# A change to a kernel

A Trainium2 kernel in Tile. Each change is traced through the code before it is run; then its result is given, and at the end why.

## The inputs

From the reference program:

~~~python
D_MODEL = 2048
BATCH = 1
SEQ = 256
DEPTH = 1
D_MIX = D_MODEL
ATTN_WIDTH = D_MIX // 2
HGRN_WIDTH = D_MIX - ATTN_WIDTH
ATTN_HEAD_DIM = 128
N_ATTN_HEADS = ATTN_WIDTH // ATTN_HEAD_DIM
HGRN_HEAD_DIM = 128
N_HGRN_HEADS = HGRN_WIDTH // HGRN_HEAD_DIM
IN_COLS = 3 * ATTN_WIDTH + 4 * HGRN_WIDTH
MOBA_BLOCK = 256
MOBA_TOPK = 3
MOBA_Q_BLOCK = 64
HGRN_CHUNK = 64
N_GROUPS = 4
EXPERTS_PER_GROUP = 4
N_EXPERTS = N_GROUPS * EXPERTS_PER_GROUP
TOPK_IN_GROUP = 2
D_EXPERT = D_MODEL // 2
RMS_EPS = 1e-6
kernel_name = "hymba_moba_hgrn2_hmoe_block"
_drawn_inputs = setup_inputs
def setup_inputs(seed: int = 0) -> dict:
    key = jax.random.key(seed)
    ks = jax.random.split(key, 16)
    f32 = jnp.float32
    def nrm(k, shape, scale):
        return jax.random.normal(k, shape, f32) * scale
    return {
        "x": nrm(ks[0], (BATCH, SEQ, D_MODEL), 1.0),
        "norm_mix_g": 1.0 + nrm(ks[1], (DEPTH, D_MODEL), 0.02),
        "w_in": nrm(ks[2], (DEPTH, D_MODEL, IN_COLS), D_MODEL ** -0.5),
        "hgrn_lb_logits": nrm(ks[3], (DEPTH + 1, HGRN_WIDTH), 0.5),
        "hgrn_out_norm_g": 1.0 + nrm(ks[4], (DEPTH, HGRN_HEAD_DIM), 0.02),
        "w_out": nrm(ks[5], (DEPTH, D_MIX, D_MODEL), D_MIX ** -0.5),
        "norm_ffn_g": 1.0 + nrm(ks[6], (DEPTH, D_MODEL), 0.02),
        "w_group_router": nrm(ks[7], (DEPTH, D_MODEL, N_GROUPS), D_MODEL ** -0.5),
        "b_group_router": nrm(ks[8], (DEPTH, N_GROUPS), 0.01),
        "w_expert_router": nrm(ks[9], (DEPTH, N_GROUPS, D_MODEL, EXPERTS_PER_GROUP), D_MODEL ** -0.5),
        "b_expert_router": nrm(ks[10], (DEPTH, N_GROUPS, EXPERTS_PER_GROUP), 0.01),
        "w_gate": nrm(ks[11], (DEPTH, N_EXPERTS, D_MODEL, D_EXPERT), D_MODEL ** -0.5),
        "w_up": nrm(ks[12], (DEPTH, N_EXPERTS, D_MODEL, D_EXPERT), D_MODEL ** -0.5),
        "w_down": nrm(ks[13], (DEPTH, N_EXPERTS, D_EXPERT, D_MODEL), D_EXPERT ** -0.5),
        "final_norm_g": 1.0 + nrm(ks[14], (D_MODEL,), 0.02),
    }
def setup_inputs(seed=0):
    import zlib
    import numpy as np
    out = dict(_drawn_inputs(seed))
    spreads = {}
    factors = {'hgrn_out_norm_g': 3.393,
     'b_group_router': 6.41,
     'b_expert_router': 21.365,
     'final_norm_g': 7.759,
     'norm_ffn_g': 4.038}
    for name, (base, spread) in spreads.items():
        noise = np.random.default_rng([zlib.crc32(name.encode()), seed]).standard_normal(out[name].shape)
        drawn = base * np.exp(spread * noise) if base else spread * noise
        out[name] = __import__('jax').numpy.asarray(drawn.astype(out[name].dtype))
    for name, factor in factors.items():
        out[name] = (out[name] * factor).astype(out[name].dtype)
    return out
~~~

## The kernel

This version passes the check below. Parts that the changes do not touch are left out, as marked.

~~~python
from collections import deque
from contextlib import ExitStack
import concourse.bass as bass
import concourse.tile as tile
from concourse import mybir
from concourse.bass import ds
from concourse._compat import with_exitstack
F32 = mybir.dt.float32
F32R = mybir.dt.float32r
BF16 = mybir.dt.bfloat16
I32 = mybir.dt.int32
U8 = mybir.dt.uint8
AF = mybir.ActivationFunctionType
ALU = mybir.AluOpType
AX = mybir.AxisListType
PSUM = bass.MemoryType.PSUM
P = 128
T = 256
NT = 2
D = 2048
NC = D // P
H = 8
DH = 128
NG = 4
NE = 16
DE = 1024
CAP = 64
EPS = 1e-6
SCALE = DH ** -0.5
FAR = 1000.0
LEVELS = (1, 2, 4, 8, 16, 32, 64)
# ... lines 32 to 39 left out
):
    nc = tc.nc
    mm = nc.tensor.matmul
    V = nc.vector
    S = nc.scalar
    cst = ctx.enter_context(tc.tile_pool(name="cst", bufs=1, side="left"))
    xpool = ctx.enter_context(tc.tile_pool(name="xpool", bufs=1, side="left"))
    cm = tc.alloc_tile_pool(name="cm", bufs=1, side="right")
    arena = ctx.enter_context(tc.tile_pool(name="arena", bufs=1, side="left"))
    pm = tc.alloc_tile_pool(name="pm", bufs=1, space=PSUM)
    def area(s, shape, dtype=F32, name="ar"):
        return arena.tile(shape, dtype, name=name, tag=f"a{s}")
    def pair(s, name):
        t = area(s, [P, 2, 1024], name=name)
        return t[:, 0], t[:, 1]
    def pbig():
        return pm.tile([P, 1024], F32, name="pp", tag="pp", bufs=2)
    def psmall():
        return pm.tile([P, 512], F32, name="pw", tag="pw", bufs=3)
    w_in_v = w_in[0].rearrange("(c p) f -> p c f", p=P)
    w_out_v = w_out[0].rearrange("(c p) f -> p c f", p=P)
    in_cols = []
    for g in range(2):
        in_cols += [1024 + 512 * g, 512 * g, 2048 + 512 * g]
    for g in range(2):
        in_cols += [4096 + 512 * g, 3072 + 512 * g, 5120 + 512 * g, 6144 + 512 * g]
    wseq = [(w_in_v, c, col) for col in in_cols for c in range(0, NC, 4)]
    wseq += [(w_out_v, 8 * hf + c, 512 * b) for hf in range(2) for b in range(4)
             for c in range(0, 8, 4)]
    raws = {}
    lastraw = None
    def issue_raw(i):
        nonlocal lastraw
        if i < len(wseq):
            src, c, col = wseq[i]
            raw = area(17 + i % 2, [P, 4, 512], name="raw")
            lastraw = nc.sync.dma_start(out=raw, in_=src[:, c:c + 4, col:col + 512]).ins
            raws[i] = raw
    X = xpool.tile([P, NT, D], F32, name="X")
    xv = x[0].rearrange("(n p) d -> p n d", p=P)
    rows = cm.tile([48, P], F32, name="rows")
    S.dma_start(out=rows[0:16], in_=norm_mix_g.rearrange("o (c p) -> (o c) p", p=P))
    S.dma_start(out=rows[16:32], in_=norm_ffn_g.rearrange("o (c p) -> (o c) p", p=P))
    S.dma_start(out=rows[32:48], in_=hgrn_lb_logits.rearrange("a (h p) -> (a h) p", p=P))
    for hf in range(2):
        for n in range(NT):
            nc.sync.dma_start(out=X[:, n, hf * 1024:(hf + 1) * 1024],
                              in_=xv[:, n, hf * 1024:(hf + 1) * 1024])
        issue_raw(hf)
    ident = cst.tile([P, P], F32, name="ident")
    nc.gpsimd.memset(ident, 1.0)
    nc.gpsimd.affine_select(out=ident, in_=ident, compare_op=ALU.is_equal, fill=0.0,
                            base=0, pattern=[[-1, P]], channel_multiplier=1)
    ones_f = cm.tile([P, 1], F32, name="ones_f")
    nc.gpsimd.memset(ones_f, 1.0)
    masks = {}
    for m in LEVELS[:5]:
        nb = 64 // m
        mf = cm.tile([P, nb, m], F32, name="mf", tag="mf", bufs=2)
# ... lines 99 to 103 left out
        mk = cm.tile([P, nb, m], U8, name=f"mask{m}")
        nc.gpsimd.tensor_copy(mk, mf)
        masks[m] = mk
    dist0 = cm.tile([P, P], F32, name="dist0")
    dist1 = cm.tile([P, T], F32, name="dist1")
# ... lines 109 to 114 left out
    slot = cst.tile([P, P], F32, name="slot")
    nc.gpsimd.iota(slot.rearrange("p (a s) -> p a s", a=2), pattern=[[0, 2], [1, CAP]],
                   base=-int(FAR), channel_multiplier=0, allow_small_or_imprecise_dtypes=True)
    before = cst.tile([P, P], BF16, name="before")
# ... lines 119 to 121 left out
    ones = cst.tile([P, P], BF16, name="ones")
    nc.gpsimd.memset(ones, 1.0)
    fold = cst.tile([P, 20], F32, name="fold")
    nc.gpsimd.memset(fold, 0.0)
    for j in range(4):
        nc.gpsimd.affine_select(out=fold, in_=fold, compare_op=ALU.not_equal, fill=1.0,
                                base=-32 * j, pattern=[[-1, 20]], channel_multiplier=1)
    rev = cst.tile([P, 4], F32, name="rev")
    nc.gpsimd.iota(rev, pattern=[[-1, 4]], base=4, channel_multiplier=0,
                   allow_small_or_imprecise_dtypes=True)
    ssq = cst.tile([P, NT, 4], F32, name="ssq")
    rin = cm.tile([P, NT], F32, name="rin")
    def rstd(dst, src, width):
        V.tensor_scalar(dst, src, 1.0 / width, EPS, ALU.mult, ALU.add)
        V.reciprocal(dst, dst)
        S.activation(dst, dst, AF.Sqrt)
    hTh = [area(0 + i, [P, 8, T], F32R, name="hTh") for i in range(2)]
    hTl = [area(2 + i, [P, 8, T], F32R, name="hTl") for i in range(2)]
    oTh = [area(4 + i, [P, 8, T], F32R, name="oTh") for i in range(2)]
    oTl = [area(6 + i, [P, 8, T], F32R, name="oTl") for i in range(2)]
    cols = cst.tile([P, 48], F32, name="cols")
    pc = psmall()
    nc.tensor.transpose(pc[:, :48], rows, ident[:48, :48])
    V.tensor_copy(cols, pc[:, :48])
    gmix = cols[:, 0:16]
    gffn = cols[:, 16:32]
    bgq = deque()
    def step(k=1):
        while k and bgq:
            try:
                next(bgq[0])
                k -= 1
            except StopIteration:
                bgq.popleft()
    def drain():
        while bgq:
            step()
    pieces = [(e, kind, i) for e in range(NE) for kind in range(3) for i in range(8)]
    slots0 = [15, 16, 10]
    slots1 = [11, 0, 1, 2, 3, 12, 13, 9, 14, 8, 4, 6, 17, 18, 5, 7, 19, 20, 21]
    NSLOT = len(slots0) + len(slots1)
    loaded = {}
    nxt = 0
    def slot_of(idx):
        n0 = len(slots0)
        return slots0[idx] if idx < n0 else slots1[(idx - n0) % len(slots1)]
    def load():
        nonlocal nxt
        e, kind, i = pieces[nxt]
        wt = area(slot_of(nxt), [P, 2048], name="wt")
        if kind < 2:
            src = (w_gate, w_up)[kind][0, e].rearrange("(c p) f -> p c f", p=P)
            nc.sync.dma_start(out=wt.rearrange("p (a b) -> p a b", a=2),
                              in_=src[:, 2 * i:2 * i + 2, :])
        elif e < NE - 1:
            nc.sync.dma_start(out=wt, in_=w_down[0, e, i * P:(i + 1) * P, :])
        else:
            b, hf = i // 2, i % 2
            nc.sync.dma_start(
                out=wt.rearrange("p (a b) -> p a b", a=4),
                in_=w_down[0, e, hf * 512:hf * 512 + 512, b * 512:(b + 1) * 512].rearrange(
                    "(c p) f -> p c f", p=P))
        loaded[nxt] = wt
        nxt += 1
    unit = 0
    ahead = {12, 20, 100, 104}
    ahead |= {112 + u for u in (1, 3, 6, 8, 11, 13, 16, 18, 21, 23, 26, 30)}
    def units():
        nonlocal unit
        i = unit // 2
        raw = raws.pop(i)
        for hf in range(2):
            t = area(19 + unit % 3, [P, 2, 2, 512], F32R, name="whl")
            S.activation(t[:, 0], raw[:, 2 * hf:2 * hf + 2], AF.Copy)
            V.tensor_tensor(t[:, 1], raw[:, 2 * hf:2 * hf + 2], t[:, 0].bitcast(F32),
                            ALU.subtract)
            if hf == 1:
                issue_raw(i + 2)
            if unit in ahead:
                with tc.issue_after(lastraw):
                    load()
            unit += 1
            yield t[:, 0], t[:, 1]
    def proj_t(hook=None):
        pp = pbig()
        for c4 in range(0, NC, 4):
            for c2, (hi, lo) in enumerate(units()):
                c = c4 + 2 * c2
                if hook:
                    hook(c)
                for k in range(2):
                    ah, al = hTh[c // 8][:, c % 8 + k], hTl[c // 8][:, c % 8 + k]
                    for j in range(4):
                        cs = slice(j * P, (j + 1) * P)
                        o = pp[:, j * T:(j + 1) * T]
                        st = c == 0 and k == 0
                        sp = c == NC - 2 and k == 1
                        mm(o, hi[:, k, cs], ah, start=st and j % 2 == 0, stop=False,
                           skip_group_check=True)
                        mm(o, hi[:, k, cs], al, start=False, stop=False, skip_group_check=True)
                        mm(o, lo[:, k, cs], ah, start=False, stop=sp, skip_group_check=True)
                step()
        return pp.rearrange("p (h t) -> p h t", h=4)
    def proj_n(aTh, aTl, c0=0, c1=NC):
        pp = pbig().rearrange("p (n f) -> p n f", n=2)
        for c4 in range(c0, c1, 4):
            for c2, (hi, lo) in enumerate(units()):
                c = c4 + 2 * c2
                for k in range(2):
                    for n in range(NT):
                        ts = slice(n * P, (n + 1) * P)
                        ah, al = aTh[c // 8][:, c % 8 + k, ts], aTl[c // 8][:, c % 8 + k, ts]
                        st = c == c0 and k == 0
                        sp = c == c1 - 2 and k == 1
                        mm(pp[:, n], ah, hi[:, k], start=st, stop=False)
                        mm(pp[:, n], ah, lo[:, k], start=False, stop=False)
                        mm(pp[:, n], al, hi[:, k], start=False, stop=sp)
                step()
        return pp
    def h_chunks(c):
        pt = psmall().rearrange("p (k t) -> p k t", k=2)
        for k in range(2):
            for n in range(NT):
                nc.tensor.transpose(pt[:, k, n * P:(n + 1) * P],
                                    X[:, n, (c + k) * P:(c + k + 1) * P], ident)
        for k in range(2):
            dh, dl = hTh[c // 8][:, c % 8 + k], hTl[c // 8][:, c % 8 + k]
            S.activation(dh, pt[:, k], AF.Copy, scale=gmix[:, c + k:c + k + 1])
            V.scalar_tensor_tensor(dl, pt[:, k], gmix[:, c + k:c + k + 1], dh.bitcast(F32),
                                   ALU.mult, ALU.subtract)
    rB = cm.tile([P, T], F32, name="rB")
    dg = cm.tile([P, NT, P], F32, name="dg")
    lb = cm.tile([P, H], F32, name="lb")
    lbc = cm.tile([P, H], F32, name="lbc")
    gno = cm.tile([P, DH], F32, name="gno")
    bias = cst.tile([P, 20], F32, name="bias")
    wr = cm.tile([P, 4, 4, 32], F32, name="wr")
    nc.gpsimd.memset(wr, 0.0)
    gfr = cm.tile([P, 4, 4], F32, name="gfr")
    def early():
        for n in range(NT):
            for hf in range(2):
                for q in range(2):
                    i = 2 * hf + q
                    jk = cst.tile([P, 512], BF16, name="jk", tag="jk", bufs=1)
                    S.activation(jk, X[:, n, i * 512:(i + 1) * 512], AF.Square,
                                 accum_out=ssq[:, n, i:i + 1])
            yield
        V.tensor_reduce(rin, ssq, AX.X, ALU.add)
        rstd(rin, rin, D)
        yield
        for n in range(NT):
            V.tensor_scalar(dg[:, n], ident, rin[:, n:n + 1], None, ALU.mult)
        pr_ = psmall()
        mm(pr_[:, :T], ones_f.to_broadcast([P, P]), dg.rearrange("p n t -> p (n t)"), start=True, stop=True)
        V.tensor_copy(rB, pr_[:, :T])
        yield
        lbm = cm.tile([P, H], F32, name="lbm")
        lbe = cm.tile([P, 2, H], F32, name="lbe")
        V.tensor_tensor(lbm, cols[:, 32:40], cols[:, 40:48], ALU.max)
        for a in range(2):
            V.tensor_tensor(lbe[:, a], cols[:, 32 + 8 * a:40 + 8 * a], lbm, ALU.subtract)
        S.activation(lbe, lbe, AF.Exp)
        V.tensor_tensor(lbm, lbe[:, 0], lbe[:, 1], ALU.add)
        V.reciprocal(lbm, lbm)
        V.tensor_tensor(lb, lbe[:, 0], lbm, ALU.mult)
        V.tensor_scalar(lbc, lb, -1.0, 1.0, ALU.mult, ALU.add)
        yield
        with tc.issue_after(lastraw):
            nc.sync.dma_start(out=gno, in_=hgrn_out_norm_g[0:1, :].to_broadcast([P, DH]))
            nc.sync.dma_start(out=bias[:, :NE], in_=b_expert_router.rearrange(
                "o g e -> o (g e)").to_broadcast([P, NE]))
            nc.sync.dma_start(out=bias[:, NE:],
                              in_=b_group_router[0:1, :].to_broadcast([P, NG]))
            nc.sync.dma_start(out=gfr, in_=norm_ffn_g[0].rearrange("(b p j) -> p b j", p=P, j=4))
        yield
        for b in range(4):
            with tc.issue_after(lastraw):
                nc.sync.dma_start(out=wr[:, b, :, NE:NE + NG],
                                  in_=w_group_router[0, b * 512:(b + 1) * 512, :].rearrange(
                                      "(p j) g -> p j g", j=4))
                for g in range(NG):
                    nc.sync.dma_start(
                        out=wr[:, b, :, 4 * g:4 * g + 4],
                        in_=w_expert_router[0, g, b * 512:(b + 1) * 512, :].rearrange(
                            "(p j) e -> p j e", j=4))
            yield
        V.tensor_tensor(wr, wr, gfr.unsqueeze(3).to_broadcast([P, 4, 4, 32]), ALU.mult)
        yield
    rBh = rB.unsqueeze(1).to_broadcast([P, 4, T])
    def hgrn(f, k, q, AT, sc, later):
        for h2 in range(2):
            pa = psmall().rearrange("p (a t) -> p a t", a=4)
            for a in range(4):
                h, n = 2 * h2 + a // 2, a % 2
                ts = slice(n * P, (n + 1) * P)
                mm(pa[:, a], k[:, h, ts], q[:, h, ts], start=True, stop=True)
            V.tensor_tensor(AT[:, 2 * h2:2 * h2 + 2].rearrange("p h n t -> p (h n) t"), pa,
                            ident.unsqueeze(1).to_broadcast([P, 4, P]), ALU.mult)
        V.tensor_tensor(q, q, f, ALU.mult)
        yield
        G = f
        go = 0
        for m in LEVELS:
# ... lines 326 to 346 left out
            if m < 64:
# ... lines 348 to 351 left out
                G = G2
# ... lines 353 to 372 left out
        os_ = cm.tile([P, NT, 4], F32, name="os", tag="os", bufs=2)
        for n in range(NT):
# ... lines 375 to 381 left out
            for h in range(4):
                jk = cm.tile([P, DH], BF16, name="jko", tag="jko", bufs=2)
# ... lines 384 to 392 left out
    def gate_out(g, sg, later):
        og = later["o"]
        V.tensor_tensor(og, og, sg.rearrange("p n (h e) -> p n h e", h=4), ALU.mult)
        yield
        for h2 in range(2):
            pt = psmall().rearrange("p (h t) -> p h t", h=2)
            for k in range(2):
                for n in range(NT):
                    nc.tensor.transpose(pt[:, k, n * P:(n + 1) * P], og[:, n, 2 * h2 + k], ident)
            cs = slice(4 * g + 2 * h2, 4 * g + 2 * h2 + 2)
            S.activation(oTh[1][:, cs], pt, AF.Copy)
            V.tensor_tensor(oTl[1][:, cs], pt, oTh[1][:, cs].bitcast(F32), ALU.subtract)
            yield
    def attention(g, qT, kT, s1, sc, later):
# ... lines 407 to 423 left out
        mx = cm.tile([P, 8], F32, name="mx", tag="mx", bufs=2)
        sm = cm.tile([P, 8], F32, name="sm", tag="sm", bufs=2)
# ... lines 426 to 463 left out
    def heads(t):
        return t.rearrange("p (h t) -> p h t", h=4)
    def tiles(t):
        return t.rearrange("p (n f) -> p n f", n=NT)
    def att_block(g, a, hook=None):
        later = {}
        kT, qT = map(heads, pair(a[0], "kq"))
        vA, s1 = pair(a[1], "vs")
        vA, s1 = tiles(vA), heads(s1)
        ps = proj_t(hook)
        V.tensor_tensor(kT, ps, rBh, ALU.mult)
        ps = proj_t()
        V.tensor_tensor(qT, ps, rBh, ALU.mult)
        bgq.append(attention(g, qT, kT, s1, area(a[2], [P, 2048], name="asc"), later))
        ps = proj_n(hTh, hTl)
        for n in range(NT):
            S.activation(vA[:, n], ps[:, n], AF.Copy, scale=rin[:, n:n + 1])
        later["vA"] = vA
    def rec_block(g, a):
        later = {}
        f, k = map(heads, pair(a[0], "fk"))
        ps = proj_t()
        V.tensor_tensor(f, ps, rBh, ALU.mult)
        S.activation(f, f, AF.Sigmoid)
        for h in range(4):
            hh = 4 * g + h
            V.tensor_scalar(f[:, h], f[:, h], lbc[:, hh:hh + 1], lb[:, hh:hh + 1],
                            ALU.mult, ALU.add)
        V.tensor_scalar(k, f, -1.0, 1.0, ALU.mult, ALU.add)
        ps = proj_t()
        q, qs = map(heads, pair(a[1], "qq"))
        V.tensor_tensor(q, ps, rBh, ALU.mult)
        S.activation(qs, q, AF.Sigmoid)
        V.tensor_tensor(q, q, qs, ALU.mult)
        AT, vv = pair(a[2], "av")
        AT = AT.rearrange("p (h n t) -> p h n t", h=4, n=NT)
        vv = tiles(vv)
        o, sg = pair(a[3], "os")
        later["o_"] = o.rearrange("p (n h e) -> p n h e", n=NT, h=4)
        bgq.append(hgrn(f, k, q, AT, area(a[4], [P, 1536], name="rsc"), later))
        ps = proj_n(hTh, hTl)
        for n in range(NT):
            S.activation(vv[:, n], ps[:, n], AF.Copy, scale=rin[:, n:n + 1])
        later["vv"] = vv
        ps = proj_n(hTh, hTl)
        sg = tiles(sg)
        for n in range(NT):
            S.activation(sg[:, n], ps[:, n], AF.Sigmoid, scale=rin[:, n:n + 1])
            V.scalar_tensor_tensor(sg[:, n], ps[:, n], rin[:, n:n + 1], sg[:, n],
                                   ALU.mult, ALU.mult)
        bgq.append(gate_out(g, sg, later))
    bgq.append(early())
    att_block(0, (8, 9, 10), h_chunks)
    att_block(1, (11, 12, 13))
    rec_block(0, (14, 8, 9, 10, 11))
    rec_block(1, (12, 13, 14, 8, 9))
    pl = pm.tile([P, T], F32, name="pl")
    x2 = X
    def out_block(b, pp, last):
        bs = slice(b * 512, (b + 1) * 512)
        for n in range(NT):
            V.tensor_tensor(x2[:, n, bs], x2[:, n, bs], pp[:, n], ALU.add)
            if last:
                jk = cst.tile([P, 512], BF16, name="jk", tag="jk", bufs=1)
                S.activation(jk, x2[:, n, bs], AF.Square, accum_out=ssq[:, n, b:b + 1])
        yield
        if not last:
            return
        for n in range(NT):
            xT = cm.tile([P, 4, P], F32, name="xT")
            pt = psmall().rearrange("p (j t) -> p j t", j=4)
            for j in range(4):
                nc.tensor.transpose(
                    pt[:, j], x2[:, n, bs].rearrange("p (q j) -> p j q", j=4)[:, j], ident)
            V.tensor_copy(xT, pt)
            yield
            for j in range(4):
                mm(pl[32 * j:32 * j + 32, n * P:(n + 1) * P], wr[:, b, j], xT[:, j],
                   start=b == 0 and n == 0, stop=b == 3, skip_group_check=True)
            yield
    for hf in range(2):
        for b in range(4):
            pp = proj_n(oTh, oTl, 8 * hf, 8 * hf + 8)
            bgq.append(out_block(b, pp, hf == 1))
    drain()
    while nxt < NSLOT:
        load()
    lt = dg.rearrange("p n t -> p (n t)")
    V.tensor_copy(lt, pl)
    plt = psmall()[:, :40].rearrange("p (n e) -> p n e", n=NT)
    for n in range(NT):
        mm(plt[:, n], lt[:, n * P:(n + 1) * P], fold, start=True, stop=True)
    r2 = cst.tile([P, NT], F32, name="r2")
    V.tensor_reduce(r2, ssq, AX.X, ALU.add)
    rstd(r2, r2, D)
    Z = cst.tile([P, 5, NT, 4], F32, name="Z")
    for n in range(NT):
        V.scalar_tensor_tensor(Z[:, :, n], plt[:, n].rearrange("p (g e) -> p g e", g=5),
                               r2[:, n:n + 1], bias.rearrange("p (g e) -> p g e", g=5),
                               ALU.mult, ALU.add)
    def first_max(dst, src, m, tmp, vm, k):
        V.tensor_reduce(m, src, AX.X, ALU.max)
        V.tensor_tensor(tmp, src, m.unsqueeze(2).to_broadcast([P, k, 4]), ALU.is_equal)
        V.tensor_tensor(tmp, tmp, rev.unsqueeze(1).to_broadcast([P, k, 4]), ALU.mult)
        V.tensor_reduce(vm, tmp, AX.X, ALU.max)
        V.tensor_tensor(dst, tmp, vm.unsqueeze(2).to_broadcast([P, k, 4]), ALU.is_equal)
    Zf = Z.rearrange("p g n e -> p (g n) e")
    ma = cst.tile([P, 10], F32, name="ma")
    mb = cst.tile([P, 8], F32, name="mb")
    vm = cst.tile([P, 10], F32, name="vm")
    tmp = cst.tile([P, 10, 4], F32, name="tmp")
    M1 = cst.tile([P, 10, 4], F32, name="M1")
    M2 = cst.tile([P, 8, 4], F32, name="M2")
    E2 = cst.tile([P, 8, 4], F32, name="E2")
# ... lines 578 to 585 left out
    selb = cst.tile([P, 4, NT, 4], BF16, name="selb")
# ... lines 587 to 593 left out
    rk = cst.tile([P, NT, 4, 4], F32, name="rk")
# ... lines 595 to 597 left out
    gs = cst.tile([P, NT], F32, name="gs")
    fac = cst.tile([P, 8], F32, name="fac")
    comb = cst.tile([P, 4, NT, 4], F32, name="comb")
    over = cst.tile([P, NT, 4, 4], F32, name="over")
    cmax = cst.tile([P, 1], F32, name="cmax")
    cmaxi = cst.tile([1, 1], I32, name="cmaxi")
    def weights_of_routes():
        V.tensor_reduce(gs, Zf[:, 8:10], AX.X, ALU.add)
        V.reciprocal(gs, gs)
        V.tensor_tensor(gs, gs, ma[:, 8:10], ALU.mult)
        V.tensor_tensor(fac, ma[:, 0:8], mb, ALU.add)
        V.reciprocal(fac, fac)
        facv = fac.rearrange("p (g n) -> p g n", g=4)
        V.tensor_tensor(facv, facv, gs.unsqueeze(1).to_broadcast([P, 4, NT]), ALU.mult)
        V.tensor_tensor(E2, Zf[:, 0:8], M2, ALU.mult)
        V.tensor_tensor(E2, E2, fac.unsqueeze(2).to_broadcast([P, 8, 4]), ALU.mult)
        V.tensor_tensor(comb, E2.rearrange("p (g n) e -> p g n e", g=4), gm, ALU.mult)
        for n in range(NT):
            V.scalar_tensor_tensor(over[:, n], pr[:, n], float(CAP), comb[:, :, n],
                                   ALU.is_ge, ALU.mult)
        V.tensor_reduce(cmax, pr[:, 2].rearrange("p g e -> p (g e)"), AX.X, ALU.max)
        V.tensor_copy(cmaxi, cmax[:1])
    weights_of_routes()
    cm.release()
    pm.release()
    mp = tc.alloc_tile_pool(name="mp", bufs=1, side="right")
    pq = tc.alloc_tile_pool(name="pq", bufs=1, space=PSUM)
    def advance():
        if nxt < len(pieces):
            load()
    def piece(e, kind, i):
        return loaded.pop((e * 3 + kind) * 8 + i)
    def pscr(tag="psc"):
        return pq.tile([P, 512], F32, name=tag, tag=tag, bufs=2)
    def gather(e):
        pg = mp.tile([P, NT, CAP], F32, name="pg")
        for n in range(NT):
            V.tensor_scalar(pg[:, n], slot[:, :CAP], rk[:, n, e:e + 1], r2[:, n:n + 1],
                            ALU.is_equal, ALU.mult)
        xn = mp.tile([P, 2, 512], F32, name="xn")
        for j in range(2):
            ps = pscr()
            for n in range(NT):
                for z in range(2):
                    b = 2 * j + z
                    mm(ps[64 * z:64 * z + 64], pg[:, n], x2[:, n, b * 512:(b + 1) * 512],
                       start=n == 0, stop=n == 1)
            S.activation(xn[:, j], ps, AF.Copy)
        xg = mp.tile([P, NC, CAP], F32, name="xg")
        for j in range(2):
            pt = pscr("pt").rearrange("p (q z s) -> p q z s", q=4, z=2)
            for q in range(4):
                nc.tensor.transpose(pt[:, q].rearrange("p z s -> p (z s)"),
                                    xn[:, j, q * P:(q + 1) * P], ident)
            for z in range(2):
                c0 = (2 * j + z) * 4
                V.tensor_tensor(xg[:, c0:c0 + 4], pt[:, :, z],
                                gffn[:, c0:c0 + 4].unsqueeze(2).to_broadcast([P, 4, CAP]),
                                ALU.mult)
        return xg
    def scatter_matrix(e):
        pcm = mp.tile([P, NT, P], F32, name="pcm")
        for n in range(NT):
            V.tensor_scalar(pcm[:, n], slot, rk[:, n, e:e + 1], comb[:, e // 4, n, e % 4:e % 4 + 1],
                            ALU.is_equal, ALU.mult)
        pt = pscr("pt").rearrange("p (n s) -> p n s", n=4)
        for n in range(NT):
            nc.tensor.transpose(pt[:, n], pcm[:, n], ident)
        pT = mp.tile([P, NT, P], F32, name="pT")
        V.tensor_copy(pT, pt[:, 0:2])
        return pT
    acc = [None, None]
    def scatter(e, pT, osb):
        for blk in range(4):
            lo = 64 * (blk % 2)
            bs = slice(blk * 512, (blk + 1) * 512)
            for n in range(NT):
                ps = pscr()
                mm(ps, pT[lo:lo + 64, n], osb[lo:lo + 64, blk // 2], start=True, stop=True)
                V.tensor_tensor(acc[n][:, bs], x2[:, n, bs] if e == 0 else acc[n][:, bs], ps,
                                ALU.add)
    def stream(ps, xg, e, kind):
        for i in range(8):
            wt = piece(e, kind, i)
            for k in range(2):
                c = 2 * i + k
                for z in range(2):
                    o = k * 1024 + z * 512
                    mm(ps[64 * z:64 * z + 64], xg[:, c], wt[:, o:o + 512],
                       start=c == 0, stop=c == NC - 1)
            advance()
    out_v = out[0].rearrange("(n p) d -> p n d", p=P)
    fs = cst.tile([P, NT, 4], F32, name="fs")
    rf = cst.tile([P, NT], F32, name="rf")
    xg = gather(0)
    pend = None
    work = None
    for e in range(NE):
        ga = pq.tile([P, 512], F32, name="ga")
        up = pq.tile([P, 512], F32, name="up")
        stream(ga, xg, e, 0)
        stream(up, xg, e, 1)
        if e == 0:
            for n in range(NT):
                acc[n] = area(slots0[n], [P, D], name=f"acc{n}")
            work = area(slots0[2], [P, 2048], name="work")
            osb = work[:, 0:1024].rearrange("p (j f) -> p j f", j=2)
            hid = work[:, 1024:1536]
            hT = work[:, 1536:2048].rearrange("p (j s) -> p j s", j=4)
        S.activation(hid, ga, AF.Silu)
        V.tensor_tensor(hid, hid, up, ALU.mult)
        if pend is not None:
            scatter(*pend)
        pT = scatter_matrix(e)
        if e + 1 < NE:
            xg = gather(e + 1)
        pt = pscr("pt").rearrange("p (j s) -> p j s", j=4)
# ... lines 715 to 717 left out
        pd = pq.tile([P, 2, 512], F32, name="pd")
        if e < NE - 1:
            for i in range(8):
                wt = piece(e, 2, i)
                z, j = i // 4, i % 4
                for blk in range(4):
                    lo = 64 * (blk % 2)
                    mm(pd[lo:lo + 64, blk // 2], hT[:, j, z * 64:z * 64 + 64],
                       wt[:, blk * 512:(blk + 1) * 512], start=i == 0, stop=i == 7)
                advance()
            S.activation(osb, pd, AF.Copy)
            pend = (e, pT, osb)
    base = (NE - 1) * 24
    sl = [slot_of(base + i) for i in (3, 0, 1)]
    gf = area(sl[0], [P, D], name="gf")
    y = [area(sl[1 + n], [P, D], name=f"y{n}") for n in range(NT)]
    nc.gpsimd.dma_start(out=gf, in_=final_norm_g.rearrange("(o d) -> o d", o=1)
                        .to_broadcast([P, D]))
    osl = osb.rearrange("p j (k f) -> p (j k) f", k=2)
    for b in range(4):
        for hf in range(2):
            wt = piece(NE - 1, 2, 2 * b + hf).rearrange("p (c f) -> p c f", c=4)
            for j in range(4):
                for z in range(2):
                    mm(pd[64 * z:64 * z + 64, b % 2, 0:256], hT[:, j, hf * 64:hf * 64 + 64],
                       wt[:, j, z * 256:(z + 1) * 256], start=hf == 0 and j == 0,
                       stop=hf == 1 and j == 3)
        S.activation(osl[:, b], pd[:, b % 2, 0:256], AF.Copy)
        bs = slice(b * 512, (b + 1) * 512)
# ... lines 747 to 755 left out
        for n in range(NT):
            jk = cst.tile([P, 512], BF16, name="jk", tag="jk", bufs=1)
# ... lines 758 to 762 left out
    for hf in range(2):
# ... lines 764 to 766 left out
        for n in range(NT):
            nc.sync.dma_start(out=out_v[:, n, hs], in_=y[n][:, hs])
    pq.release()
    mp.release()
    overv = over.rearrange("p n g e -> p n (g e)")
    nover = nc.values_load(cmaxi[:1, :1], min_val=0, max_val=T)
    with tc.If(nover > CAP):
        with tc.tile_pool(name="ovp", bufs=1, space=PSUM) as ovp:
            free = [s for s in range(NSLOT) if s not in slots0 + sl]
            h2T = [area(free.pop(), [P, 8, T], name="h2T") for _ in range(2)]
            oc = cst.tile([P, NT], F32, name="oc")
            for n in range(NT):
                xs = area(free.pop(), [P, D], name="xs")
                V.tensor_scalar(xs, x2[:, n], r2[:, n:n + 1], None, ALU.mult)
                for c in range(NC):
                    pt = ovp.tile([P, P], F32, name="pt", tag="pt", bufs=2)
                    nc.tensor.transpose(pt, xs[:, c * P:(c + 1) * P], ident)
                    V.tensor_scalar(h2T[c // 8][:, c % 8, n * P:(n + 1) * P], pt,
                                    gffn[:, c:c + 1], None, ALU.mult)
# ... lines 786 to 789 left out
            with tc.For_i(0, NE, 1) as e:
                wi = 0
                def rows4(src, c, c0):
                    nonlocal wi
                    wt = wts[wi % 4]
                    wi += 1
                    nc.sync.dma_start(out=wt, in_=src[0, ds(e, 1), c * P:(c + 4) * P,
                                                      c0:c0 + 512].rearrange(
                        "o (c p) f -> p (o c) f", p=P))
                    return wt
                V.tensor_copy(oc, overv[:, :, ds(e, 1)].rearrange("p n o -> p (n o)"))
                for fb in range(2):
                    for kind, src in ((0, w_gate), (1, w_up)):
                        ps = ovp.tile([P, NT, 512], F32, name="ps", tag="ps", bufs=2)
# ... lines 804 to 813 left out
                    for j in range(4):
                        for n in range(NT):
                            pt = ovp.tile([P, P], F32, name="pt", tag="pt", bufs=2)
                            nc.tensor.transpose(pt, hd[:, n, j * P:(j + 1) * P], ident)
                            V.tensor_copy(hTo[:, 4 * fb + j, n * P:(n + 1) * P], pt)
                for b in range(4):
                    ps = ovp.tile([P, NT, 512], F32, name="ps", tag="ps", bufs=2)
# ... lines 821 to 835 left out
_INS = ['x', 'norm_mix_g', 'w_in', 'hgrn_lb_logits', 'hgrn_out_norm_g', 'w_out', 'norm_ffn_g',
        'w_group_router', 'b_group_router', 'w_expert_router', 'b_expert_router',
        'w_gate', 'w_up', 'w_down', 'final_norm_g']
_OUTS = [((1, 256, 2048), 'float32')]
def kernel(**inputs):
# ... lines 841 to 847 left out
    for name in _INS:
        a = _np.ascontiguousarray(inputs[name])
        arrays[f"in_{name}_dram"] = a
        args.append(nc.dram_tensor(f"in_{name}_dram", a.shape, _mybir.dt.from_np(a.dtype),
                                   kind="ExternalInput").ap())
    for i, (shape, dtype) in enumerate(_OUTS):
        dt = _mybir.dt.from_np(_np.dtype(dtype))
        args.append(nc.dram_tensor(f"out_{i}_dram", shape, dt, kind="ExternalOutput").ap())
# ... lines 856 to 861 left out
~~~

## The check

Each version is built for the chip and then run in the instruction-level simulator with its race detector on. The run must end, and the outputs must be finite and agree with the reference within bounds. A version can fail by a data race, a semaphore race, a deadlock, NaN or inf, wrong values, a read of memory that it has not written, or a refusal by the build. The simulator fills memory that was never written with NaN and refuses most reads of bytes that still belong to an earlier tile. Tile gives a tile its slot at its first write; tiles of one tag take their slots in the order in which the code first writes them, while other ready work may be reordered; a deadlock over slots is found when the kernel is built.

## Change 1, to the kernel above

~~~diff
--- before.py
+++ after.py
@@ -63,29 +63,41 @@
         in_cols += [1024 + 512 * g, 512 * g, 2048 + 512 * g]
     for g in range(2):
         in_cols += [4096 + 512 * g, 3072 + 512 * g, 5120 + 512 * g, 6144 + 512 * g]
-    wseq = [(w_in_v, c, col) for col in in_cols for c in range(0, NC, 4)]
-    wseq += [(w_out_v, 8 * hf + c, 512 * b) for hf in range(2) for b in range(4)
-             for c in range(0, 8, 4)]
+    wseq = [(w_in_v, c, 4, col) for col in in_cols for c in range(0, NC, 4)]
+    half0 = [(512 * b, 512) for b in range(4)]
+    half1 = half0[:3] + [(1536, 256), (1792, 256)]
+    for c0, blocks in ((0, half0), (8, half1)):
+        wseq += [(w_out_v, c0 + c, 2048 // w, col) for col, w in blocks
+                 for c in range(0, 8, 2048 // w)]
     raws = {}
     lastraw = None
     def issue_raw(i):
         nonlocal lastraw
         if i < len(wseq):
-            src, c, col = wseq[i]
-            raw = area(17 + i % 2, [P, 4, 512], name="raw")
-            lastraw = nc.sync.dma_start(out=raw, in_=src[:, c:c + 4, col:col + 512]).ins
+            src, c, k, col = wseq[i]
+            w = 2048 // k
+            raw = area(17 + i % 2, [P, k, w], name="raw")
+            for h in ((0, k // 2), (k // 2, k)) if i == 0 else ((0, k),):
+                lastraw = nc.sync.dma_start(
+                    out=raw[:, h[0]:h[1]], in_=src[:, c + h[0]:c + h[1], col:col + w]).ins
             raws[i] = raw
     X = xpool.tile([P, NT, D], F32, name="X")
     xv = x[0].rearrange("(n p) d -> p n d", p=P)
-    rows = cm.tile([48, P], F32, name="rows")
-    S.dma_start(out=rows[0:16], in_=norm_mix_g.rearrange("o (c p) -> (o c) p", p=P))
-    S.dma_start(out=rows[16:32], in_=norm_ffn_g.rearrange("o (c p) -> (o c) p", p=P))
-    S.dma_start(out=rows[32:48], in_=hgrn_lb_logits.rearrange("a (h p) -> (a h) p", p=P))
-    for hf in range(2):
-        for n in range(NT):
-            nc.sync.dma_start(out=X[:, n, hf * 1024:(hf + 1) * 1024],
-                              in_=xv[:, n, hf * 1024:(hf + 1) * 1024])
-        issue_raw(hf)
+    grow = cm.tile([16, P], F32, name="grow")
+    S.dma_start(out=grow, in_=norm_mix_g.rearrange("o (c p) -> (o c) p", p=P))
+    rows = cm.tile([32, P], F32, name="rows")
+    frow = cst.tile([16, P], F32, name="frow")
+    def load_x(q):
+        nc.sync.dma_start(out=X[:, :, q * 512:(q + 1) * 512], in_=xv[:, :, q * 512:(q + 1) * 512])
+    load_x(0)
+    issue_raw(0)
+    load_x(1)
+    issue_raw(1)
+    load_x(2)
+    load_x(3)
+    S.dma_start(out=rows[0:16], in_=norm_ffn_g.rearrange("o (c p) -> (o c) p", p=P))
+    S.dma_start(out=rows[16:32], in_=hgrn_lb_logits.rearrange("a (h p) -> (a h) p", p=P))
+    S.dma_start(out=frow, in_=final_norm_g.rearrange("(c p) -> c p", p=P))
     ident = cst.tile([P, P], F32, name="ident")
     nc.gpsimd.memset(ident, 1.0)
     nc.gpsimd.affine_select(out=ident, in_=ident, compare_op=ALU.is_equal, fill=0.0,
@@ -129,7 +141,9 @@
     rev = cst.tile([P, 4], F32, name="rev")
     nc.gpsimd.iota(rev, pattern=[[-1, 4]], base=4, channel_multiplier=0,
                    allow_small_or_imprecise_dtypes=True)
-    ssq = cst.tile([P, NT, 4], F32, name="ssq")
+    ssq = cst.tile([P, NT, 5], F32, name="ssq")
+    rf = cst.tile([P, NT], F32, name="rf")
+    nc.gpsimd.memset(rf, 1.0)
     rin = cm.tile([P, NT], F32, name="rin")
     def rstd(dst, src, width):
         V.tensor_scalar(dst, src, 1.0 / width, EPS, ALU.mult, ALU.add)
@@ -140,11 +154,13 @@
     oTh = [area(4 + i, [P, 8, T], F32R, name="oTh") for i in range(2)]
     oTl = [area(6 + i, [P, 8, T], F32R, name="oTl") for i in range(2)]
     cols = cst.tile([P, 48], F32, name="cols")
-    pc = psmall()
-    nc.tensor.transpose(pc[:, :48], rows, ident[:48, :48])
-    V.tensor_copy(cols, pc[:, :48])
     gmix = cols[:, 0:16]
     gffn = cols[:, 16:32]
+    def columns(dst, src, k):
+        pc = psmall()
+        nc.tensor.transpose(pc[:, :k], src, ident[:k, :k])
+        V.tensor_copy(dst, pc[:, :k])
+    columns(gmix, grow, 16)
     bgq = deque()
     def step(k=1):
         while k and bgq:
@@ -157,14 +173,14 @@
         while bgq:
             step()
     pieces = [(e, kind, i) for e in range(NE) for kind in range(3) for i in range(8)]
-    slots0 = [15, 16, 10]
-    slots1 = [11, 0, 1, 2, 3, 12, 13, 9, 14, 8, 4, 6, 17, 18, 5, 7, 19, 20, 21]
-    NSLOT = len(slots0) + len(slots1)
+    first = [15, 16, 10, 11, 0, 1, 2, 3, 12, 13, 9, 14, 8, 4, 6, 17, 18, 5, 7, 19, 20, 21]
+    NSLOT = len(first)
+    alias = first[13:16]
+    cycle = [s for s in first if s not in alias]
     loaded = {}
     nxt = 0
     def slot_of(idx):
-        n0 = len(slots0)
-        return slots0[idx] if idx < n0 else slots1[(idx - n0) % len(slots1)]
+        return first[idx] if idx < NSLOT else cycle[(idx - NSLOT) % len(cycle)]
     def load():
         nonlocal nxt
         e, kind, i = pieces[nxt]
@@ -177,10 +193,13 @@
             nc.sync.dma_start(out=wt, in_=w_down[0, e, i * P:(i + 1) * P, :])
         else:
             b, hf = i // 2, i % 2
-            nc.sync.dma_start(
-                out=wt.rearrange("p (a b) -> p a b", a=4),
-                in_=w_down[0, e, hf * 512:hf * 512 + 512, b * 512:(b + 1) * 512].rearrange(
-                    "(c p) f -> p c f", p=P))
+            k = 4 if b < 3 else 2
+            for a in range(0, 4, k):
+                r0 = (hf * 4 + a) * P
+                nc.sync.dma_start(
+                    out=wt.rearrange("p (a b) -> p a b", a=4)[:, a:a + k],
+                    in_=w_down[0, e, r0:r0 + k * P, b * 512:(b + 1) * 512].rearrange(
+                        "(c p) f -> p c f", p=P))
         loaded[nxt] = wt
         nxt += 1
     unit = 0
@@ -190,10 +209,11 @@
         nonlocal unit
         i = unit // 2
         raw = raws.pop(i)
+        k = raw.shape[1] // 2
         for hf in range(2):
-            t = area(19 + unit % 3, [P, 2, 2, 512], F32R, name="whl")
-            S.activation(t[:, 0], raw[:, 2 * hf:2 * hf + 2], AF.Copy)
-            V.tensor_tensor(t[:, 1], raw[:, 2 * hf:2 * hf + 2], t[:, 0].bitcast(F32),
+            t = area(19 + unit % 3, [P, 2, k, 1024 // k], F32R, name="whl")
+            S.activation(t[:, 0], raw[:, k * hf:k * hf + k], AF.Copy)
+            V.tensor_tensor(t[:, 1], raw[:, k * hf:k * hf + k], t[:, 0].bitcast(F32),
                             ALU.subtract)
             if hf == 1:
                 issue_raw(i + 2)
@@ -222,22 +242,22 @@
                         mm(o, lo[:, k, cs], ah, start=False, stop=sp, skip_group_check=True)
                 step()
         return pp.rearrange("p (h t) -> p h t", h=4)
-    def proj_n(aTh, aTl, c0=0, c1=NC):
-        pp = pbig().rearrange("p (n f) -> p n f", n=2)
-        for c4 in range(c0, c1, 4):
-            for c2, (hi, lo) in enumerate(units()):
-                c = c4 + 2 * c2
-                for k in range(2):
+    def proj_n(aTh, aTl, c0=0, c1=NC, w=512):
+        pp = pbig().rearrange("p (n f) -> p n f", n=2)[:, :, 0:w]
+        c = c0
+        while c < c1:
+            for hi, lo in units():
+                for k in range(1024 // w):
                     for n in range(NT):
                         ts = slice(n * P, (n + 1) * P)
-                        ah, al = aTh[c // 8][:, c % 8 + k, ts], aTl[c // 8][:, c % 8 + k, ts]
-                        st = c == c0 and k == 0
-                        sp = c == c1 - 2 and k == 1
-                        mm(pp[:, n], ah, hi[:, k], start=st, stop=False)
+                        ah, al = aTh[c // 8][:, c % 8, ts], aTl[c // 8][:, c % 8, ts]
+                        mm(pp[:, n], ah, hi[:, k], start=c == c0, stop=False)
                         mm(pp[:, n], ah, lo[:, k], start=False, stop=False)
-                        mm(pp[:, n], al, hi[:, k], start=False, stop=sp)
+                        mm(pp[:, n], al, hi[:, k], start=False, stop=c == c1 - 1)
+                    c += 1
                 step()
         return pp
+    h_last = [None]
     def h_chunks(c):
         pt = psmall().rearrange("p (k t) -> p k t", k=2)
         for k in range(2):
@@ -246,7 +266,7 @@
                                     X[:, n, (c + k) * P:(c + k + 1) * P], ident)
         for k in range(2):
             dh, dl = hTh[c // 8][:, c % 8 + k], hTl[c // 8][:, c % 8 + k]
-            S.activation(dh, pt[:, k], AF.Copy, scale=gmix[:, c + k:c + k + 1])
+            h_last[0] = S.activation(dh, pt[:, k], AF.Copy, scale=gmix[:, c + k:c + k + 1]).ins
             V.scalar_tensor_tensor(dl, pt[:, k], gmix[:, c + k:c + k + 1], dh.bitcast(F32),
                                    ALU.mult, ALU.subtract)
     rB = cm.tile([P, T], F32, name="rB")
@@ -255,19 +275,19 @@
     lbc = cm.tile([P, H], F32, name="lbc")
     gno = cm.tile([P, DH], F32, name="gno")
     bias = cst.tile([P, 20], F32, name="bias")
-    wr = cm.tile([P, 4, 4, 32], F32, name="wr")
+    wr = cm.tile([P, NC, 32], F32, name="wr")
     nc.gpsimd.memset(wr, 0.0)
-    gfr = cm.tile([P, 4, 4], F32, name="gfr")
+    gfr = cm.tile([P, NC], F32, name="gfr")
     def early():
-        for n in range(NT):
-            for hf in range(2):
-                for q in range(2):
-                    i = 2 * hf + q
+        for i in range(7):
+            yield
+        for i in range(4):
+            for n in range(NT):
+                with tc.issue_after(h_last[0]):
                     jk = cst.tile([P, 512], BF16, name="jk", tag="jk", bufs=1)
                     S.activation(jk, X[:, n, i * 512:(i + 1) * 512], AF.Square,
                                  accum_out=ssq[:, n, i:i + 1])
-            yield
-        V.tensor_reduce(rin, ssq, AX.X, ALU.add)
+        V.tensor_reduce(rin, ssq[:, :, 0:4], AX.X, ALU.add)
         rstd(rin, rin, D)
         yield
         for n in range(NT):
@@ -276,6 +296,7 @@
         mm(pr_[:, :T], ones_f.to_broadcast([P, P]), dg.rearrange("p n t -> p (n t)"), start=True, stop=True)
         V.tensor_copy(rB, pr_[:, :T])
         yield
+        columns(cols[:, 16:48], rows, 32)
         lbm = cm.tile([P, H], F32, name="lbm")
         lbe = cm.tile([P, 2, H], F32, name="lbe")
         V.tensor_tensor(lbm, cols[:, 32:40], cols[:, 40:48], ALU.max)
@@ -293,20 +314,22 @@
                 "o g e -> o (g e)").to_broadcast([P, NE]))
             nc.sync.dma_start(out=bias[:, NE:],
                               in_=b_group_router[0:1, :].to_broadcast([P, NG]))
-            nc.sync.dma_start(out=gfr, in_=norm_ffn_g[0].rearrange("(b p j) -> p b j", p=P, j=4))
-        yield
-        for b in range(4):
+        yield
+        for col, w in half1:
+            j, c = w // P, col // P
             with tc.issue_after(lastraw):
-                nc.sync.dma_start(out=wr[:, b, :, NE:NE + NG],
-                                  in_=w_group_router[0, b * 512:(b + 1) * 512, :].rearrange(
-                                      "(p j) g -> p j g", j=4))
+                nc.sync.dma_start(out=gfr[:, c:c + j], in_=norm_ffn_g[0, col:col + w].rearrange(
+                    "(p j) -> p j", j=j))
+                nc.sync.dma_start(out=wr[:, c:c + j, NE:NE + NG],
+                                  in_=w_group_router[0, col:col + w, :].rearrange(
+                                      "(p j) g -> p j g", j=j))
                 for g in range(NG):
                     nc.sync.dma_start(
-                        out=wr[:, b, :, 4 * g:4 * g + 4],
-                        in_=w_expert_router[0, g, b * 512:(b + 1) * 512, :].rearrange(
-                            "(p j) e -> p j e", j=4))
-            yield
-        V.tensor_tensor(wr, wr, gfr.unsqueeze(3).to_broadcast([P, 4, 4, 32]), ALU.mult)
+                        out=wr[:, c:c + j, 4 * g:4 * g + 4],
+                        in_=w_expert_router[0, g, col:col + w, :].rearrange(
+                            "(p j) e -> p j e", j=j))
+            yield
+        V.tensor_tensor(wr, wr, gfr.unsqueeze(2).to_broadcast([P, NC, 32]), ALU.mult)
         yield
     rBh = rB.unsqueeze(1).to_broadcast([P, 4, T])
     def hgrn(f, k, q, AT, sc, later):
@@ -519,32 +542,36 @@
     rec_block(1, (12, 13, 14, 8, 9))
     pl = pm.tile([P, T], F32, name="pl")
     x2 = X
-    def out_block(b, pp, last):
-        bs = slice(b * 512, (b + 1) * 512)
+    def out_block(b, col, w, pp, last):
+        bs = slice(col, col + w)
         for n in range(NT):
             V.tensor_tensor(x2[:, n, bs], x2[:, n, bs], pp[:, n], ALU.add)
             if last:
                 jk = cst.tile([P, 512], BF16, name="jk", tag="jk", bufs=1)
-                S.activation(jk, x2[:, n, bs], AF.Square, accum_out=ssq[:, n, b:b + 1])
+                S.activation(jk[:, 0:w], x2[:, n, bs], AF.Square, accum_out=ssq[:, n, b:b + 1])
         yield
         if not last:
             return
+        k = w // P
         for n in range(NT):
             xT = cm.tile([P, 4, P], F32, name="xT")
             pt = psmall().rearrange("p (j t) -> p j t", j=4)
-            for j in range(4):
+            for j in range(k):
                 nc.tensor.transpose(
-                    pt[:, j], x2[:, n, bs].rearrange("p (q j) -> p j q", j=4)[:, j], ident)
-            V.tensor_copy(xT, pt)
-            yield
-            for j in range(4):
-                mm(pl[32 * j:32 * j + 32, n * P:(n + 1) * P], wr[:, b, j], xT[:, j],
-                   start=b == 0 and n == 0, stop=b == 3, skip_group_check=True)
-            yield
-    for hf in range(2):
-        for b in range(4):
-            pp = proj_n(oTh, oTl, 8 * hf, 8 * hf + 8)
-            bgq.append(out_block(b, pp, hf == 1))
+                    pt[:, j], x2[:, n, bs].rearrange("p (q j) -> p j q", j=k)[:, j], ident)
+            V.tensor_copy(xT[:, 0:k], pt[:, 0:k])
+            yield
+            for j in range(k):
+                mm(pl[32 * j:32 * j + 32, n * P:(n + 1) * P], wr[:, col // P + j], xT[:, j],
+                   start=b == 0 and n == 0, stop=b == (4 if j < 2 else 2),
+                   skip_group_check=True)
+            yield
+    for hf, blocks in ((0, half0), (1, half1)):
+        for b, (col, w) in enumerate(blocks):
+            pp = proj_n(oTh, oTl, 8 * hf, 8 * hf + 8, w)
+            bgq.append(out_block(b, col, w, pp, hf == 1))
+        if hf == 0:
+            S.activation(rf[:, 0:1], rf[:, 0:1], AF.Sqrt)
     drain()
     while nxt < NSLOT:
         load()
@@ -617,7 +644,6 @@
                                    ALU.is_ge, ALU.mult)
         V.tensor_reduce(cmax, pr[:, 2].rearrange("p g e -> p (g e)"), AX.X, ALU.max)
         V.tensor_copy(cmaxi, cmax[:1])
-    weights_of_routes()
     cm.release()
     pm.release()
     mp = tc.alloc_tile_pool(name="mp", bufs=1, side="right")
@@ -688,8 +714,8 @@
             advance()
     out_v = out[0].rearrange("(n p) d -> p n d", p=P)
     fs = cst.tile([P, NT, 4], F32, name="fs")
-    rf = cst.tile([P, NT], F32, name="rf")
     xg = gather(0)
+    weights_of_routes()
     pend = None
     work = None
     for e in range(NE):
@@ -699,8 +725,8 @@
         stream(up, xg, e, 1)
         if e == 0:
             for n in range(NT):
-                acc[n] = area(slots0[n], [P, D], name=f"acc{n}")
-            work = area(slots0[2], [P, 2048], name="work")
+                acc[n] = area(alias[n], [P, D], name=f"acc{n}")
+            work = area(alias[2], [P, 2048], name="work")
             osb = work[:, 0:1024].rearrange("p (j f) -> p j f", j=2)
             hid = work[:, 1024:1536]
             hT = work[:, 1536:2048].rearrange("p (j s) -> p j s", j=4)
@@ -731,8 +757,13 @@
     sl = [slot_of(base + i) for i in (3, 0, 1)]
     gf = area(sl[0], [P, D], name="gf")
     y = [area(sl[1 + n], [P, D], name=f"y{n}") for n in range(NT)]
-    nc.gpsimd.dma_start(out=gf, in_=final_norm_g.rearrange("(o d) -> o d", o=1)
-                        .to_broadcast([P, D]))
+    S.activation(rf[:, 0:1], rf[:, 0:1], AF.Sqrt)
+    for q in range(4):
+        ps = pscr("pt").rearrange("p (c f) -> p c f", c=4)
+        for c in range(4):
+            mm(ps[:, c], ident[0:16, 4 * q + c:4 * q + c + 1].to_broadcast([16, P]), frow,
+               start=True, stop=True)
+        S.activation(gf[:, q * 512:(q + 1) * 512], ps.rearrange("p c f -> p (c f)"), AF.Copy)
     osl = osb.rearrange("p j (k f) -> p (j k) f", k=2)
     for b in range(4):
         for hf in range(2):
@@ -772,7 +803,7 @@
     nover = nc.values_load(cmaxi[:1, :1], min_val=0, max_val=T)
     with tc.If(nover > CAP):
         with tc.tile_pool(name="ovp", bufs=1, space=PSUM) as ovp:
-            free = [s for s in range(NSLOT) if s not in slots0 + sl]
+            free = [s for s in range(NSLOT) if s not in alias + sl]
             h2T = [area(free.pop(), [P, 8, T], name="h2T") for _ in range(2)]
             oc = cst.tile([P, NT], F32, name="oc")
             for n in range(NT):
~~~

### Trace

1. The diff, in order.
   - `wseq` gains a chunk count, and half 1 of `w_out` gets two 256-wide blocks. `issue_raw` uses tags a17/a18, and raw 0 comes in two DMAs.
   - `rows` splits into `grow` [16,P] and `rows` [32,P], and `frow` [16,P] is new. `X` loads by quarters.
   - `ssq` grows to [P,NT,5]. `rf` moves up, with a memset.
   - `columns()` replaces one transpose, in tag pw.
   - The slots become `first`, `alias` and `cycle`. `load` splits some last pieces in two.
   - `units` and `proj_n` take a width. `h_chunks` records `h_last`.
   - `wr` and `gfr` are flattened. `early()` starts with seven bare yields, then the squares, `rin`, `rB` and the `rows` columns.
   - `out_block` takes col and w. A dummy Sqrt is run on `rf`.
   - `weights_of_routes()` moves after `gather(0)`.
   - `acc` and `work` use `alias`. `gf` comes from matmuls through tag pt. `free` uses `alias`.

2. Does `wseq` still match its consumers? Part one has 14 column blocks with 4 raws each, so 56 raws and 112 units. Half 0 gives 4*2 = 8 raws. Half 1 gives 3*2 + 1 + 1 = 8 raws. The total is 72 raws and 144 units, and the last `ahead` entry is 142. For w=256, k=8, so one raw holds chunks 8..15. Each unit has `raw.shape[1] // 2` = 4 chunks, `1024 // w` = 4, and c advances 8, 12, 16. The unit tile is [P,2,4,256], the same 2048 elements. This closes.

3. Are the inputs of the first block written? `columns(gmix, grow, 16)` writes cols 0:16 before `h_chunks` reads `gmix`. `ident` is built before it. `X` quarter q feeds chunks 4q..4q+3, and all four `load_x` calls precede the first hook. Raw 0 is covered by chunk ranges (0,2) and (2,4). This closes.

4. When does `early()` write `rB`? `bgq.append(early())` precedes `att_block(0, ...)`, so `early()` is at the head of the queue.
   - In `proj_t`, `step()` is inside `for c2, (hi, lo) in enumerate(units())`. c4 takes 0, 4, 8, 12 and `units()` yields twice, so one `proj_t` makes 8 calls of `step()`, each one `next`.
   - Calls 1 to 7, after c = 0, 2, ..., 12, each stop at a yield of `for i in range(7): yield`.
   - Call 8, after c = 14, runs the eight squares, `V.tensor_reduce(rin, ssq[:, :, 0:4], ...)` and `rstd(rin, rin, D)`, then stops at the yield below.
   - Call 9 would run `dg`, the ones matmul and `V.tensor_copy(rB, pr_[:, :T])`.

5. What reads `rB` between calls 8 and 9? `att_block` continues with `ps = proj_t(hook)` and then `V.tensor_tensor(kT, ps, rBh, ALU.mult)`. `rBh` is `rB.unsqueeze(1).to_broadcast(...)`, a view of the same tile, not a copy. Call 9 comes only inside the second `proj_t`, after its first unit. The old generator wrote `rB` at its fourth call (two squares stages, `rstd`, `rB`), well within 8. Dependencies are tracked in the order the code issues instructions, so the later copy into `rB` becomes a write after this read and cannot feed it. Could another line write `rB` earlier? The printed lines have only that one `tensor_copy`, and nothing memsets it. The omitted lines before the tile is created cannot write it. The read therefore meets bytes of `cm` that were never written, on every schedule.

6. Is the second use sound? `qT` reads `rB` after 16 calls, so it is written by then. `rin` is written at call 8, before the `vA` scaling. `lb` and `lbc` come at call 10, long before `rec_block`. Only the first `kT` multiply is exposed.

7. Do the router parts agree? For `half1`, col // P gives 0, 4, 8, 12, 14 and w // P gives 4, 4, 4, 2, 2. `wr` and `out_block` both take row p*j + jj of the block. The stop flags are b==4 for j<2 and b==2 for j≥2, the last block that touches each strip. The `start` matmuls are only at b==0, n==0. By the Trainium skill's PSUM page, a start clears written-bits for the bank and the quadrants written, so each 32-row strip clears its own. All five `ssq` columns are written before `r2` reduces them. These close.

8. Do the slots hold? `first[13:16]` is [4, 6, 17], which hold pieces 13, 14, 15, read in the `up` stream of e=0 before `acc` and `work` are written. `cycle` has 19 entries. Piece 22 takes slot 15 of piece 0, and piece 35 takes slot 18 of piece 16, so reuse distance is 19. `advance()` after piece p requests piece p+22, whose slot piece p+3 frees, the same lead as before. Slot 17 gets piece 15 at unit 142, after raw 70 is read in units 140 and 141.

9. Does `gf` stall? Piece 363 is at cycle index 341 % 19 = 18, slot 21, which piece 382 takes next. `gf` waits for piece 382, read at b=3. Two pt buffers can fill meanwhile, while the printed loop matmuls use `pd`. Whether lines 747 to 755 use tag pt is not shown, so no deadlock is claimed. The values are right: column 4q+c of `ident` selects row 4q+c of `frow`, with 16 partitions on both operands.

10. Does the moved `weights_of_routes()` lose an operand? It reads `pr`, whose definition is in left-out lines, after `pm.release()`. If `pr` is a PSUM tile of `pm`, that would matter, but the lines are not printed and nothing is concluded.

11. Weighing: the certain and earliest fault is the read of `rB` in the first `V.tensor_tensor(kT, ps, rBh, ALU.mult)`, one generator call ahead of its only writer. It should surface as a read of never-written memory. NaN in `kT`, or a refusal over a tile with no slot, is a less likely form. The remaining open points rest on unseen lines.

Verdict before the run: it reads memory that it has not written, or goes out of bounds (chance of passing: 4 in 100).

### Result

The version read memory that it had not written, or went out of bounds.

~~~text
RuntimeError: Attempt to read data for sbuf tensor rB_171 (id: 43) accessed memory that's uninitialized
~~~

## Trying a fix

Steps 4 and 5 found this fault. The message's `rB_171` is the tile `rB`, read through `rBh` in the first `kT` multiply after generator call 8, while its only writer waits for call 9. Joining the `rin` and `rB` stages supplies the write at call 8 and keeps the squares behind the last `h_chunks`.

~~~diff
--- before.py
+++ after.py
@@ -290,5 +290,4 @@
         V.tensor_reduce(rin, ssq[:, :, 0:4], AX.X, ALU.add)
         rstd(rin, rin, D)
-        yield
         for n in range(NT):
             V.tensor_scalar(dg[:, n], ident, rin[:, n:n + 1], None, ALU.mult)
~~~

Call 8 now issues the squares, `rin`, `dg`, the ones matmul and the copy into `rB` before `kT` reads it. `early()` takes 16 calls instead of 17, so the first `attention` starts at call 17, as before the change. No tile or buffer is added. The main risk is a hidden second fault: `weights_of_routes()` reads `pr` after `pm.release()`, and the lines defining `pr` are left out. The waits around `gf` also remain unproved. Chance of passing: 80 in 100.

The patched version passed the check.

The run confirms that the first `kT` multiply now finds `rB` written, and that neither the moved `weights_of_routes()` nor the wait around `gf` fails this check. It does not show that their order holds elsewhere, and the patched version was not run on a chip. The patch cures the fault. It gives up only the separate generator stage between `rin` and `rB`; the seven yields and the squares behind `h_chunks` stay.

## Why change 1 failed

The deciding rule comes from the code and the message: a read must be issued after its writer, because dependencies follow the order in which the code issues instructions. Before the change, the short start of `early()` put the copy into `rB` at call 4, with four calls of the first `proj_t` to spare. A chip would be harmed too: the keys of the first attention block would be scaled by leftover bytes (not run).

The trace in hindsight. Steps 4 and 5 decided it, and their counts hold.

Step 8 is partly false. "Piece 22 takes slot 15 of piece 0 ... so reuse distance is 19": that first distance is 22, and 19 holds from piece 16 on. "whose slot piece p+3 frees, the same lead as before" fails for p = 0 to 12, where `first[p]` is freed by piece p itself; the old list gave p+3 there as well.

Steps 9 and 10 rested on left-out lines. The patched version keeps the `gf` matmuls and the moved `weights_of_routes()`, so neither fails the check; the chip is not settled by that.

To carry over. When work in a generator is delayed by extra yields, count the `next` calls made before the first instruction that reads its result, and compare with the call that writes it. A broadcast view such as `rBh` counts as a read of the tile.
